# A change to a kernel

A Trainium2 kernel in Tile for eight cores. Each change is traced through the code before it is run; then its result is given, and at the end why.

## The inputs

From the reference program:

~~~python
D_MODEL = 1024
BATCH = 1
SEQ = 512
DEPTH = 1
SSD_HEADS = 16
SSD_HEAD_DIM = 64
SSD_INNER = SSD_HEADS * SSD_HEAD_DIM
SSD_GROUPS = 2
SSD_STATE = 128
SSD_CONV_DIM = SSD_INNER + 2 * SSD_GROUPS * SSD_STATE
CONV_WIDTH = 4
SSD_CHUNK = 128
ATT_HEADS = 8
ATT_KV_HEADS = 2
ATT_HEAD_DIM = 64
ATT_WIDTH = ATT_HEADS * ATT_HEAD_DIM
IDX_HEADS = 4
IDX_HEAD_DIM = 64
TOPK_MAX = 256
Q_BLOCK = 128
POOL_WINDOWS = (2, 4, 8, 16)
POOL_GROUPS = 4
POOL_GROUP_DIM = 128
POOL_WIDTH = POOL_GROUPS * POOL_GROUP_DIM
N_BRANCH = 3
FFN_HIDDEN = ((8 * D_MODEL // 3 + 255) // 256) * 256
EPS = 1e-6
IN_SIZES = (SSD_INNER, SSD_CONV_DIM, SSD_HEADS, ATT_WIDTH, ATT_KV_HEADS * ATT_HEAD_DIM, ATT_KV_HEADS * ATT_HEAD_DIM, IDX_HEADS * IDX_HEAD_DIM, IDX_HEAD_DIM, IDX_HEADS, POOL_WIDTH, N_BRANCH * D_MODEL)
kernel_name = "hybrid_ssd_dsa_pool_gated_block"
_first_inputs = setup_float32
_narrow_inputs = setup_float32
~~~

The reference program's inputs, by name, type and shape, before any split over the cores:

~~~text
x: bfloat16 [1, 512, 1024]
norm1_w: bfloat16 [1, 1024]
w_in: bfloat16 [1, 1024, 7252]
conv_w: bfloat16 [1, 4, 1536]
conv_b: bfloat16 [1, 1536]
dt_bias: bfloat16 [1, 16]
a_log: bfloat16 [1, 16]
d_skip: bfloat16 [1, 16]
ssd_norm_w: bfloat16 [1, 1024]
pool_w: bfloat16 [1, 4, 128, 128]
pool_scale: bfloat16 [1, 512]
w_up_ssd: bfloat16 [1, 1024, 1024]
w_up_attn: bfloat16 [1, 512, 1024]
w_up_pool: bfloat16 [1, 512, 1024]
w_out: bfloat16 [1, 1024, 1024]
norm2_w: bfloat16 [1, 1024]
w_ffn_in: bfloat16 [1, 1024, 5632]
w_ffn_out: bfloat16 [1, 2816, 1024]
final_norm_w: bfloat16 [1024]
~~~

## The kernel

This version passes the check below. Parts that the changes do not touch are left out, as marked.

~~~python
import concourse.bass as bass
import concourse.tile as tile
from concourse import mybir
F32 = mybir.dt.float32
BF = mybir.dt.bfloat16
ALU = mybir.AluOpType
ACTF = mybir.ActivationFunctionType
AX = mybir.AxisListType
ET = mybir.EngineType
D = 1024
T = 512
EPS = 1e-6
NEG = -1e30
Z0, X0, B0, C0, DT0, Q0, K0, V0, QI0, KI0, WI0, U0, G0 = (
    0, 1024, 2048, 2304, 2560, 2576, 3088, 3216, 3344, 3600, 3664, 3668, 4180)
FH = 2816
FS = FH // 8
MT = ((0, 128), (128, 128), (256, 96))
NB = 10
SEGO = (0, 512, 896, 1152)
def input_shard_spec():
    return {}
def kernel(tc, ins, outs):
    nc = tc.nc
    groups = [list(range(8))]
    x = ins["x"][0]
    w_in = ins["w_in"][0]
    out = outs[0][0]
    mm = nc.tensor.matmul
    vec_, act_, pool_ = nc.vector, nc.scalar, nc.gpsimd
    with (
        tc.manual_schedule(engines={ET.PE, ET.Activation, ET.DVE, ET.Pool, ET.SP}),
        tc.sbuf_pool(name="cst", bufs=1) as cst,
        tc.sbuf_pool(name="wts", bufs=1) as wts,
        tc.sbuf_pool(name="act", bufs=1) as act,
        tc.psum_pool(name="ps", bufs=6) as ps,
        tc.psum_pool(name="pt", bufs=2) as pt,
    ):
        def bank(name, dt=F32, n=512):
            return ps.tile([128, n], dt, name=name, tag="mm")
        def v8(p):
            return p[:].rearrange("p (m q) -> p m q", m=8)
        rG = act.tile([128, 8, 3, 64], BF, name="rG")
        rP = act.tile([128, 8, 64], BF, name="rP")
        rA2 = act.tile([128, 8, 64], BF, name="rA2")
        rE1 = act.tile([128, 3, 8, 64], BF, name="rE1")
        rE2 = act.tile([128, 2, 8, 64], BF, name="rE2")
        with tc.collective(replica_groups=groups, shared_outs=[rG[:], rP[:], rA2[:], rE1[:], rE2[:]], sems=6) as cc:
            sG, sP, sA2, sE1, sKV, sE2 = cc.sems
            def r128(v):
                return v.rearrange("(k p) -> k p", p=128)
            def wsl(c0, n):
                return w_in[:, bass.ds(c0, n)].rearrange("(k p) n -> p k n", p=128)
            chain = []
            def ld(o, i, after=None):
                d = nc.sync.dma_start(out=o, in_=i)
                prev = after if after is not None else (chain[-4] if len(chain) >= 4 else None)
                if prev is not None:
                    tc.add_manual_dep(d.ins, prev.ins.name, mybir.DependencyInfo(mybir.DependencyClass.Sync, mybir.DependencyReason.DATA),
                                      reason="queue depth")
                chain.append(d)
            def wld(name, c0, n, parts=2, after=None):
                t = wts.tile([128, 8, n], BF, name=name)
                src = wsl(c0, n)
                q = 8 // parts
                for i in range(parts):
                    ld(t[:, q * i:q * i + q, :], src[:, q * i:q * i + q, :], after)
                return t
            wqi = wts.tile([128, 8, 324], BF, name="wqi")
            xx = act.tile([128, 4, D], BF, name="xx")
            act_.dma_start(out=xx[:, 0, :], in_=x[0:128, :])
            w1r = cst.tile([8, 128], BF, name="w1r")
            act_.dma_start(out=w1r[:], in_=r128(ins["norm1_w"][0]))
            pid_sp = nc.sync.partition_id()
            pid_g = nc.gpsimd.partition_id()
            ug = pid_sp // 2
            x0 = act.tile([67, D], BF, name="x0")
            nc.sync.dma_start(out=x0[3:67, :], in_=x[bass.ds(pid_sp * 64, 64), :])
            nc.sync.dma_start(out=x0[0:3, :], in_=x[bass.ds((pid_sp + 7) % 8 * 64 + 61, 3), :])
            nc.sync.dma_start(out=xx[:, 1, :], in_=x[128:256, :])
            nc.sync.dma_start(out=wqi[:], in_=wsl(QI0, 324))
            for n in (2, 3):
                nc.sync.dma_start(out=xx[:, n, :], in_=x[128 * n:128 * n + 128, :])
            rows = cst.tile([26, 128], BF, name="rows")
            cw, cb = ins["conv_w"][0], ins["conv_b"]
            for j in range(4):
                nc.sync.dma_start(out=rows[4 + 4 * j:8 + 4 * j, :], in_=cw[j, 1024:1536].rearrange("(t c) -> t c", t=4))
            nc.sync.dma_start(out=rows[21:25, :], in_=cb[0, 1024:1536].rearrange("(t c) -> t c", t=4))
            nc.sync.dma_start(out=rows[0:4, :], in_=cw[:, bass.ds(pid_sp * 128, 128)])
            nc.sync.dma_start(out=rows[20:21, :], in_=cb[:, bass.ds(pid_sp * 128, 128)])
            nc.sync.dma_start(out=rows[25:26, :], in_=ins["pool_scale"][:, bass.ds(ug * 128, 128)])
            wBC = wts.tile([128, 8, 512], BF, name="wBC")
            bcs = wsl(B0, 512)
            for i in range(2):
                ld(wBC[:, 2 * i:2 * i + 2, :], bcs[:, 2 * i:2 * i + 2, :])
            h2 = cst.tile([128, 6], BF, name="h2")
            for i, nm in enumerate(("dt_bias", "a_log", "d_skip")):
                nc.sync.dma_start(out=h2[:, 2 * i:2 * i + 2], in_=ins[nm][:, bass.ds(pid_sp * 2, 2)].to_broadcast([128, 2]))
            zrow = cst.tile([128, T], BF, name="zrow")
            vec_.memset(zrow[:], 0.0)
            epsc = cst.tile([128, 1], F32, name="epsc")
            vec_.memset(epsc[:], EPS)
            oneb = cst.tile([128, 128], BF, name="oneb")
            vec_.memset(oneb[:], 1.0)
            onem = cst.tile([128, 128], BF, name="onem")
            vec_.memset(onem[:], 1.0 / D)
            def rsqrt(o, i, tmp):
                act_.activation(out=tmp, in_=i, func=ACTF.Sqrt, bias=epsc[:i.shape[0]])
                vec_.reciprocal(out=o, in_=tmp)
            def warm(n):
                p = pt.tile([128, T], F32, name="warm", tag="tr")
                for _ in range(n):
                    mm(p[:], lhsT=oneb[:], rhs=zrow[:], start=True, stop=True)
            one_f = cst.tile([128, 128], F32, name="one_f")
            pool_.memset(one_f[:], 1.0)
            idf = cst.tile([128, 128], F32, name="idf")
            pool_.affine_select(out=idf[:], in_=one_f[:], compare_op=ALU.is_equal, fill=0.0, base=0,
                                pattern=[[-1, 128]], channel_multiplier=1)
            idb = cst.tile([128, 128], BF, name="idb")
            pool_.tensor_copy(out=idb[:], in_=idf[:])
            tb = cst.tile([128, 2], F32, name="tb")
            act_.activation(out=tb[:, 0:1], in_=epsc[:], func=ACTF.Sqrt)
            ftab = cst.tile([67, 8], F32, name="ftab")
            pool_.memset(ftab[:], 1.0)
            pool_.memset(ftab[0:3, 0:1], 0.0)
            flag = cst.tile([67, 1], F32, name="flag")
            pool_.tensor_copy(out=flag[:], in_=ftab[:, bass.ds(pid_g, 1)])
            dup = cst.tile([128, 128], BF, name="dup")
            for a in range(2):
                dv = dup[64 * a:64 * a + 64, :].rearrange("k (b c l) -> k c b l", b=4, c=2)
                for b in range(2):
                    pool_.tensor_copy(out=dv[:, b], in_=idf[64 * a:64 * a + 64, 64 * a:64 * a + 64].rearrange("k (b l) -> k b l", b=4))
            qibd = act.tile([128, 2, 128], BF, name="qibd")
            pool_.memset(qibd[:], 0.0)
            which = cst.tile([1, 128], F32, name="which")
            pool_.iota(which[:].rearrange("p (b c l) -> p b c l", b=4, c=2), pattern=[[0, 4], [1, 2], [0, 16]], base=1, channel_multiplier=0,
                       allow_small_or_imprecise_dtypes=True)
            qrow = cst.tile([1, 128], F32, name="qrow")
            pool_.iota(qrow[:].rearrange("p (b c l) -> p b c l", b=4, c=2), pattern=[[16, 4], [0, 2], [1, 16]], base=0, channel_multiplier=0,
                       allow_small_or_imprecise_dtypes=True)
            qtab = cst.tile([1, 8], F32, name="qtab")
            pool_.iota(qtab[:], pattern=[[64, 8]], base=0, channel_multiplier=0, allow_small_or_imprecise_dtypes=True)
            pool_.tensor_scalar(out=qrow[:], in0=qrow[:], scalar1=qtab[:, bass.ds(pid_g, 1)], scalar2=None, op0=ALU.add)
            kpos = cst.tile([128, T], F32, name="kpos")
            pool_.iota(kpos[:], pattern=[[1, T]], base=0, channel_multiplier=0, allow_small_or_imprecise_dtypes=True)
            pows = cst.tile([128, NB], F32, name="pows")
            for i in range(NB):
                vec_.memset(pows[:, i:i + 1], 1.0625 * 3.0 ** -(i + 1))
            warm(8)
            ssq = act.tile([128, 5, 2], F32, name="ssq")
            rstd = act.tile([128, 5], F32, name="rstd")
            rms = act.tile([128, 5], F32, name="rms")
            def sq_act(src, n, c):
                jk = act.tile([128, D], BF, name="jk", tag="segd", bufs=2)
                act_.activation(out=jk[:src.shape[0], :src.shape[1]], in_=src, func=ACTF.Square, scale=1.0 / 32.0, accum_out=ssq[:src.shape[0], n, c:c + 1])
            def sq_vec(src, n, c):
                jk = act.tile([128, D], BF, name="jk", tag="segd", bufs=2)
                return vec_.scalar_tensor_tensor(out=jk[:src.shape[0], :src.shape[1]], in0=src, scalar=1.0 / D, in1=src,
                                          op0=ALU.mult, op1=ALU.mult, accum_out=ssq[:src.shape[0], n, c:c + 1])
            sq_act(x0[:, 0:512], 4, 0)
            sq_vec(x0[:, 512:], 4, 1)
            vec_.tensor_tensor(out=ssq[:67, 4, 0:1], in0=ssq[:67, 4, 0:1], in1=ssq[:67, 4, 1:2], op=ALU.add)
            act_.activation(out=rms[:67, 4:5], in_=ssq[:67, 4, 0:1], func=ACTF.Sqrt, bias=epsc[:67])
            sq_act(xx[:, 0, :], 0, 0)
            sq_act(xx[:, 1, :], 1, 0)
            xop = pt.tile([128, 8, 68], BF, name="xop", tag="tr")
            for k in range(8):
                nc.tensor.transpose(xop[:, k, 0:67], x0[:, k * 128:(k + 1) * 128], idb[:67, :67])
            vps = pt.tile([128, 64], BF, name="vps", tag="tr")
            nc.tensor.transpose(vps[:, 0:8], w1r[:, :], idb[:8, :8])
            w1 = cst.tile([128, 8], F32, name="w1")
            xoT = act.tile([128, 8, 64], BF, name="xoT")
            vec_.reciprocal(out=rstd[:67, 4:5], in_=rms[:67, 4:5])
            x0n = act.tile([67, D], BF, name="x0n", tag="L", bufs=2)
            vec_.tensor_scalar(out=x0n[:], in0=x0[:], scalar1=rstd[:67, 4:5], scalar2=flag[:], op0=ALU.mult, op1=ALU.mult)
            vec_.tensor_copy(out=w1[:], in_=vps[:, 0:8])
            vec_.tensor_copy(out=xoT[:], in_=xop[:, :, 3:67])
            warm(3)
            xwp = pt.tile([128, 8, 68], BF, name="xwp", tag="tr")
            for k in range(8):
                nc.tensor.transpose(xwp[:, k, 0:67], x0n[:, k * 128:(k + 1) * 128], idb[:67, :67])
            warm(1)
            xw = act.tile([128, 8, 68], BF, name="xw")
            for h in range(2):
                sl = slice(4 * h, 4 * h + 4)
                vec_.tensor_tensor(out=xw[:, sl, 0:67], in0=xwp[:, sl, 0:67], in1=w1[:, sl].unsqueeze(2).to_broadcast([128, 4, 67]), op=ALU.mult)
            xo = xw[:, :, 3:67]
            def rst(a):
                sl = slice(2 * a, 2 * a + 2)
                act_.activation(out=rms[:, sl], in_=ssq[:, sl, 0], func=ACTF.Sqrt, bias=epsc[:])
            def scale(a):
                sl = slice(2 * a, 2 * a + 2)
                vec_.reciprocal(out=rstd[:, sl], in_=rms[:, sl])
                for n in (2 * a, 2 * a + 1):
                    vec_.tensor_scalar(out=xx[:, n, :], in0=xx[:, n, :], scalar1=rstd[:, n:n + 1], scalar2=None, op0=ALU.mult)
            rst(0)
            sq_act(xx[:, 2, :], 2, 0)
            sq_act(xx[:, 3, :], 3, 0)
            rst(1)
            sE1t = act.tile([128, 3, 64], BF, name="sE1t")
            e1 = bank("e1")
            for a in range(2):
                for k in range(8):
                    mm(e1[64 * a:64 * a + 64, 0:64], lhsT=wqi[:, k, 256:320], rhs=xo[:, k, :], start=(k == 0), stop=(k == 7))
            e1c = vec_.tensor_copy(out=sE1t[:, 0, :], in_=e1[:, 0:64])
            cc.remote_dma_broadcast_einops(rE1[:, 0], sE1t[:, 0], remote_sem=sE1, repeat="R P F -> S P R F")
            scale(0)
            for i in (2, 3):
# ... lines 209 to 217 left out
            wi = act.tile([128, 2], F32, name="wi")
            vec_.tensor_copy(out=wi[0:64, :], in_=qip[0:64, 128:132:2])
            vec_.tensor_copy(out=wi[64:128, :], in_=qip[64:128, 129:132:2])
            wx = wld("wx", pid_sp * 128 + X0, 128)
            wkv = wts.tile([128, 8, 386], BF, name="wkv")
            ld(wkv[:, :, 256:258], wsl(pid_sp * 2 + DT0, 2))
            for h in range(2):
                ld(wkv[:, 4 * h:4 * h + 4, 258:386], wsl(ug * 128 + U0, 128)[:, 4 * h:4 * h + 4, :])
            for h in range(2):
                ld(wkv[:, 4 * h:4 * h + 4, 0:256], wsl(K0, 256)[:, 4 * h:4 * h + 4, :])
            rows2 = cst.tile([24, 128], BF, name="rows2")
            for i, nm in enumerate((ins["norm2_w"][0], ins["final_norm_w"], ins["ssd_norm_w"][0])):
                nc.sync.dma_start(out=rows2[8 * i:8 * i + 8, :], in_=r128(nm))
            wq = wts.tile([128, 8, 512], BF, name="wq", tag="wq")
            for h in range(4):
                ld(wq[:, 2 * h:2 * h + 2, :], wsl(Q0, 512)[:, 2 * h:2 * h + 2, :])
            wz = wld("wz", pid_sp * 128 + Z0, 128)
            pw = wts.tile([128, 128], BF, name="pw")
            nc.sync.dma_start(out=pw[:], in_=ins["pool_w"][0].rearrange("g c d -> (g c) d")[bass.ds(ug * 128, 128), :])
            wg = wld("wg", pid_sp * 384 + G0, 384, 4)
            wpa = wts.tile([128, 8, D], BF, name="wpa")
            for h in range(4):
# ... lines 240 to 245 left out
            def wfull(name, src):
                t = wts.tile([128, 8, D], BF, name=name)
                for q in range(8):
                    ld(t[:, q, :], src[128 * q:128 * q + 128, :])
                return t
            wus = wfull("wus", ins["w_up_ssd"][0])
            wo = wfull("wo", ins["w_out"][0])
            wfi = wts.tile([128, 8, 2, FS], BF, name="wfi")
            wfo = wts.tile([128, 3, D], BF, name="wfo", tag="wq")
            def ldfi(q, after=None):
                for ab in (1, 0):
                    ld(wfi[:, 4 * q:4 * q + 4, ab, :],
                       ins["w_ffn_in"][0][512 * q:512 * q + 512, bass.ds(pid_sp * FS + ab * FH, FS)].rearrange("(k p) n -> p k n", p=128), after)
            def ldfo(after):
                for i, (o, n) in enumerate(MT):
                    ld(wfo[:n, i, :], ins["w_ffn_out"][0][bass.ds(pid_sp * FS + o, n), :], after)
            ldfi(0)
            ldfi(1)
            xT = act.tile([128, 8, T], BF, name="xT", tag="R8")
            xtp = [ps.tile([128, 2, T], BF, name="xtp", tag="mm") for _ in range(4)]
            warm(2)
            wcp = pt.tile([128, 64], F32, name="wcp", tag="tr")
            mm(wcp[:, 0:1], lhsT=which[0:1, :], rhs=one_f[0:1, 0:1], start=True, stop=True)
            mm(wcp[:, 1:2], lhsT=qrow[0:1, :], rhs=one_f[0:1, 0:1], start=True, stop=True)
            wcol = cst.tile([128, 2], F32, name="wcol")
            act_.copy(out=wcol[:], in_=wcp[:, 0:2])
            cmask = cst.tile([128, 512], BF, name="cmask")
# ... lines 273 to 275 left out
            vps2 = pt.tile([128, 64], BF, name="vps2", tag="tr")
            nc.tensor.transpose(vps2[:, 0:26], rows[:, :], idb[:26, :26])
            vec = cst.tile([128, 26], F32, name="vec")
            act_.copy(out=vec[:], in_=vps2[:, 0:26])
            pad = act.tile([128, T + 3], BF, name="pad")
            pool_.memset(pad[:, 0:3], 0.0)
            diag = act.tile([128, 20, 128], BF, name="diag")
# ... lines 283 to 291 left out
            etp = pt.tile([128, 128], BF, name="etp", tag="tr")
            nc.tensor.transpose(etp[:], dup[:], idb[:])
            et = cst.tile([128, 128], BF, name="et")
# ... lines 295 to 299 left out
            def xev(b):
                for k in (2 * b, 2 * b + 1):
                    if b % 2:
                        act_.activation(out=xT[:, k, :], in_=xtp[b][:, k % 2, :], func=ACTF.Copy, scale=w1[:, k:k + 1])
                    else:
                        vec_.tensor_scalar(out=xT[:, k, :], in0=xtp[b][:, k % 2, :], scalar1=w1[:, k:k + 1], scalar2=None, op0=ALU.mult)
            xev(0)
            xev(1)
            xev(3)
            cc.wait_inc(sE1, 16, acquire=[rE1[:, 0]])
            kiT = rE1[:, 0].rearrange("p r f -> p (r f)")
            rs = []
            for i in range(2):
                sp = bank("sp")
                mm(sp[:], lhsT=qibd[:, i, :], rhs=kiT, start=True, stop=True)
                r = act.tile([128, T], BF, name=f"relu{i}")
                vec_.tensor_scalar(out=r[:], in0=sp[:], scalar1=0.0, scalar2=wi[:, i:i + 1], op0=ALU.max, op1=ALU.mult)
                rs.append(r)
            def proj(w, name, n=128):
                p = bank(name)
                for k in range(8):
                    mm(p[:n, :], lhsT=w(k), rhs=xT[:, k, :], start=(k == 0), stop=(k == 7))
                return p
            sE2t = act.tile([128, 8, 2, 64], BF, name="sE2t")
            def bc(t):
                p = bank("bc")
                for k in range(8):
                    mm(p[:, 0:67], lhsT=wBC[:, k, 128 * t:128 * t + 128], rhs=xw[:, k, 0:67], start=(k == 0), stop=(k == 7))
                bp = act.tile([128, 67], BF, name=f"bp{t}")
                act_.copy(out=bp[:], in_=p[:, 0:67])
                return bp
            def bconv(t, bp):
                p = bank("bcv")
                for j in range(4):
                    mm(p[:, 0:64], lhsT=diag[:, 4 + 4 * j + t, :], rhs=bp[:, j:j + 64], start=(j == 0), stop=(j == 3))
                gsl = slice(4 * (t % 2), 4 * (t % 2) + 4)
                act_.activation(out=sE2t[:, gsl, t // 2, :], in_=p[:, 0:64].unsqueeze(1).to_broadcast([128, 4, 64]), func=ACTF.Silu,
                                bias=vec[:, 21 + t:22 + t])
# ... lines 338 to 340 left out
            score = act.tile([128, T], F32, name="score")
# ... lines 342 to 346 left out
            amask = act.tile([128, T], BF, name="amask")
            def search():
                mnx = act.tile([128, 4], F32, name="mnx")
# ... lines 350 to 353 left out
                stp = act.tile([128, NB], F32, name="stp")
                off = act.tile([128, NB], F32, name="off")
                vec_.tensor_scalar(out=stp[:], in0=pows[:], scalar1=mnx[:, 2:3], scalar2=None, op0=ALU.mult)
                vec_.tensor_scalar(out=off[:], in0=stp[:], scalar1=wcol[:, 0:1], scalar2=None, op0=ALU.mult)
                lo = act.tile([128, NB + 1], F32, name="lo")
                up = act.tile([128, NB + 1], F32, name="up")
                own = act.tile([128, NB + 1], F32, name="own")
                md = act.tile([128, NB + 1], F32, name="md")
                cnt = act.tile([128, NB], F32, name="cnt")
                oth = act.tile([128, NB], F32, name="oth")
# ... lines 364 to 367 left out
                ge = act.tile([128, T], BF, name="ge")
# ... lines 369 to 386 left out
            def tick(n):
                for _ in range(2 * n):
                    next(se, None)
            tri = cst.tile([128, 512], BF, name="tri")
# ... lines 391 to 393 left out
            neg = cst.tile([128, 128], BF, name="neg")
# ... lines 395 to 398 left out
            xdt = act.tile([128, 2, 4, 128], BF, name="xdt")
            pool_.memset(xdt[:], 0.0)
            qbd = act.tile([128, 4, 128], BF, name="qbd")
            pool_.memset(qbd[:], 0.0)
            dcol = act.tile([128, 1], F32, name="dcol")
            pool_.tensor_copy(out=dcol[0:64, :], in_=h2[0:64, 4:5])
            pool_.tensor_copy(out=dcol[64:128, :], in_=h2[64:128, 5:6])
            wins = cst.tile([128, 4], F32, name="wins")
            for i in range(4):
                pool_.memset(wins[:, i:i + 1], float(2 << i))
            win = cst.tile([128, 1], F32, name="win")
            pool_.tensor_copy(out=win[:], in_=wins[:, bass.ds(pid_g // 2, 1)])
            dif = cst.tile([128, 144], F32, name="dif")
            pool_.iota(dif[:], pattern=[[1, 144]], base=0, channel_multiplier=-1, allow_small_or_imprecise_dtypes=True)
            inw = cst.tile([128, 144], F32, name="inw")
# ... lines 414 to 416 left out
            cnts = cst.tile([128, 2], F32, name="cnts")
# ... lines 418 to 420 left out
            pbd = cst.tile([128, 2, 144], BF, name="pbd")
            dcn = cst.tile([128, 128], F32, name="dcn")
# ... lines 423 to 426 left out
            ict = cst.tile([128, 17], F32, name="ict")
# ... lines 428 to 434 left out
            for t in range(2):
                cc.remote_dma_broadcast_einops(rE2[:, t], sE2t[:, :, t, :], remote_sem=sE2, rearrange="R P S F -> S P R F")
            us = act.tile([128, 4, 128], BF, name="us")
            dt = act.tile([128, 4, 2], F32, name="dt")
            vps_ = []
            def du(c):
                vp = bank("vp")
                for k in range(8):
                    mm(vp[:, 0:130], lhsT=xT[:, k, c * 128:(c + 1) * 128], rhs=wkv[:, k, 256:386], start=(k == 0), stop=False)
                mm(vp[:, 0:2], lhsT=idb[:], rhs=h2[:, 0:2], start=False, stop=True)
                vps_.append(vp)
# ... lines 446 to 448 left out
            xs = act.tile([128, T], BF, name="xs")
# ... lines 450 to 455 left out
            ea = act.tile([128, 2], F32, name="ea")
            act_.activation(out=ea[:], in_=h2[:, 2:4], func=ACTF.Exp)
            ah = act.tile([128, 4, 2], BF, name="ah")
# ... lines 459 to 462 left out
            tp = pt.tile([128, T], BF, name="tpx", tag="tr")
            for c in range(4):
                nc.tensor.transpose(tp[:, c * 128:(c + 1) * 128], xs[:, c * 128:(c + 1) * 128], idb[:])
            vps3 = pt.tile([128, 64], BF, name="vps3", tag="tr")
            nc.tensor.transpose(vps3[:, 0:24], rows2[:, :], idb[:24, :24])
            vec2 = cst.tile([128, 24], F32, name="vec2")
            act_.copy(out=vec2[:], in_=vps3[:, 0:24])
            w2h = act.tile([128, 8], F32, name="w2h")
            pool_.tensor_scalar(out=w2h[:], in0=vec2[:, 0:8], scalar1=0.5, scalar2=None, op0=ALU.mult)
            id2 = cst.tile([128, 128], BF, name="id2")
            pool_.tensor_scalar(out=id2[:], in0=idf[:], scalar1=2.0, scalar2=None, op0=ALU.mult)
            xsT = act.tile([128, T], BF, name="xsT")
# ... lines 475 to 493 left out
            for t in (1, 2):
                cc.remote_dma_broadcast_einops(rE1[:, t], sE1t[:, t], remote_sem=sKV, repeat="R P F -> S P R F")
            acp = bank("acp")
            acv = acp[:, 0:8].rearrange("p (c j) -> p c j", c=4)
# ... lines 498 to 501 left out
            nac = act.tile([128, 16], F32, name="nac")
# ... lines 503 to 505 left out
            def seg(j):
                ab = bank("ab")
                for c in range(4):
                    mm(ab[:, 128 * c:], lhsT=ah[:, c, j:j + 1].to_broadcast([128, 128]), rhs=tri[:, :T - 128 * c], start=(c == 0), stop=(c == 3))
                abs_.append(ab)
                ad = bank("ad")
                for c in range(4):
                    mm(ad[:, 128 * c:128 * c + 128], lhsT=ah[:, c, j:j + 1].to_broadcast([128, 128]), rhs=tri[:, 0:128], start=(c == 0), stop=False)
                mm(ad[:].rearrange("p (b l) -> p b l", b=4), lhsT=idb[:], rhs=neg[:].unsqueeze(1).to_broadcast([128, 4, 128]), start=False, stop=True)
                segs.append(ad[:].rearrange("p (b l) -> p b l", b=4))
            def decay(j):
                ab, segd = abs_[j], segs[j]
                L = act.tile([128, 1280], BF, name="L", tag="L", bufs=2)
                for b in range(3):
                    o, n = SEGO[b], T - 128 * b
                    act_.activation(out=L[:, o + 128:o + n], in_=ab[:, 128 * b + 128:], func=ACTF.Exp, scale=-1.0, bias=nacs[:, b, j:j + 1])
                for b in range(4):
                    o = SEGO[b]
                    act_.activation(out=L[:, o:o + 128], in_=segd[:, b, :], func=ACTF.Exp, scale=-1.0, bias=nacl[:, b, j:j + 1])
                Ls.append(L)
            tick(5)
            icr = cst.tile([128, 17], F32, name="icr")
# ... lines 528 to 535 left out
            plb = act.tile([128, T], BF, name="plb")
            act_.activation(out=plb[:, 16:], in_=pp[:, 16:], func=ACTF.Copy, scale=icr[:, 16:17])
            seg(1)
            cc.wait_inc(sE2, 32, acquire=[rE2[:]])
            BT, CT = [rE2[:, t].rearrange("p r f -> p (r f)") for t in range(2)]
            cbt = act.tile([128, 1280], BF, name="cbt")
            cbps = []
            def cb_(bs):
                p = pt.tile([128, T], F32, name="cbp", tag="tr")
                o, w = 0, []
                for b in bs:
                    n = T - 128 * b
                    mm(p[:, o:o + n], lhsT=BT[:, b * 128:(b + 1) * 128], rhs=CT[:, b * 128:], start=True, stop=True)
                    w.append((cbt[:, SEGO[b]:SEGO[b] + n], p[:, o:o + n]))
                    o += n
                for d, s in w:
                    act_.copy(out=d, in_=s)
# ... lines 553 to 555 left out
            th = act.tile([128, T], BF, name="th")
# ... lines 557 to 559 left out
            sGt = act.tile([128, 8, 3, 64], BF, name="sGt")
            def gatep(b):
                return proj(lambda k: wg[:, k, 128 * b:128 * b + 128], "gp")
            def gatee(b, p):
                act_.activation(out=sGt[:, :, b, :], in_=p[:].rearrange("p (s f) -> p s f", s=8), func=ACTF.Tanh, scale=0.5)
            tick(3)
            vec_.tensor_tensor(out=plb[:, 0:16], in0=pp[:, 0:16], in1=icr[:, 0:16], op=ALU.mult)
            sPt = act.tile([128, 8, 64], BF, name="sPt")
            mp = bank("mp")
            mm(mp[:], lhsT=pw[:], rhs=plb[:], start=True, stop=True)
            act_.activation(out=sPt[:], in_=mp[:].rearrange("p (s f) -> p s f", s=8), func=ACTF.Copy, scale=vec[:, 25:26])
            cc.remote_dma_broadcast_einops(rP[:], sPt[:], remote_sem=sP, rearrange="R P S F -> S P R F")
            gp0 = gatep(0)
            gatee(0, gp0)
            sz = act.tile([128, T], BF, name="sz")
            cc.wait_inc(sKV, 32, acquire=[rE1[:, 1:3]])
            kT = rE1[:, 1].rearrange("p r f -> p (r f)")
            att = act.tile([128, 8, T], BF, name="att", tag="xx")
# ... lines 578 to 587 left out
            for i in range(4):
                mx = act.tile([128, 4], F32, name=f"mx{i}")
# ... lines 590 to 594 left out
            vtp = pt.tile([128, T], BF, name="vtp", tag="tr")
            for c in range(4):
                nc.tensor.transpose(vtp[:, c * 128:(c + 1) * 128], rE1[:, 2, 2 * c:2 * c + 2].rearrange("p r f -> p (r f)"), idb[:])
            v2 = act.tile([128, 4, 128], BF, name="v2")
# ... lines 599 to 607 left out
            def prob(i):
                vec_.reciprocal(out=mxs[i][:, 2:3], in_=mxs[i][:, 1:2])
                pn = act.tile([128, T], BF, name=f"pn{i}", tag="pn", bufs=2)
                vec_.tensor_scalar(out=pn[:], in0=prs[i], scalar1=mxs[i][:, 2:3], scalar2=None, op0=ALU.mult)
                tp = pt.tile([128, T], BF, name="tpp", tag="tr")
                for c in range(4):
                    nc.tensor.transpose(tp[:, c * 128:(c + 1) * 128], pn[:, c * 128:(c + 1) * 128], idb[:])
                return tp[:].rearrange("p (c q) -> p c q", c=4)
            gp2 = gatep(2)
            tvs = [prob(0), prob(1)]
            y1 = act.tile([128, T], F32, name="y1")
            vec_.scalar_tensor_tensor(out=y1[:], in0=xs[:], scalar=dcol[:], in1=yp[:], op0=ALU.mult, op1=ALU.add)
            sA2t = act.tile([128, 8, 64], BF, name="sA2t")
            vec_.scalar_tensor_tensor(out=sA2t[:].rearrange("p s f -> p (s f)"), in0=y1[:], scalar=0.5, in1=sz[:], op0=ALU.mult, op1=ALU.mult)
            cc.remote_dma_broadcast_einops(rA2[:], sA2t[:], remote_sem=sA2, rearrange="R P S F -> S P R F")
            gatee(2, gp2)
            cc.remote_dma_broadcast_einops(rG[:].rearrange("p r t f -> p r (t f)"), sGt[:].rearrange("p r t f -> p r (t f)"),
                                           remote_sem=sG, rearrange="R P S F -> S P R F")
            vec_.tensor_copy(out=pT[:, :, 0, :], in_=tvs[0])
            vec_.tensor_copy(out=pT[:, :, 1, :], in_=tvs[1])
            act_.activation(out=tb[:, 1:2], in_=epsc[:], func=ACTF.Sqrt)
            cc.wait_inc(sP, 16, acquire=[rP[:]])
            u1 = bank("u1")
            for m in range(8):
                for k in range(4):
                    mm(v8(u1)[:, m, :], lhsT=wup[:, k, m * 128:(m + 1) * 128], rhs=rP[:, 2 * k, :], start=(k == 0), stop=(k == 3))
            tvs.append(prob(2))
            tvs.append(prob(3))
            cc.wait_inc(sA2, 16, acquire=[rA2[:]])
            nsq = act.tile([128, 8, 64], BF, name="nsq", tag="sq")
            act_.activation(out=nsq[:], in_=rA2[:], func=ACTF.Square)
            act_.copy(out=pT[:, :, 2, :], in_=tvs[2])
            vec_.tensor_copy(out=pT[:, :, 3, :], in_=tvs[3])
            ya = act.tile([128, 4, 64], BF, name="ya")
            def bq(r):
                return r[:].unsqueeze(1).to_broadcast([128, 8, 64])
            def bm(c0):
                return vec2[:, c0:c0 + 8].unsqueeze(2).to_broadcast([128, 8, 64])
            yw = act.tile([128, 8, 64], BF, name="yw")
            pool_.tensor_tensor(out=yw[:], in0=rA2[:], in1=bm(16), op=ALU.mult)
            nyp = bank("nyp")
            for k in range(8):
                mm(nyp[:, 0:64], lhsT=onem[:], rhs=nsq[:, k, :], start=(k == 0), stop=(k == 7))
            ry = act.tile([128, 64], F32, name="ry")
            nya = act.tile([128, 64], F32, name="nya")
            rsqrt(ry[:], nyp[:, 0:64], nya[:])
            u0s = []
            def u0m(h):
                u0 = bank("u0")
                u0v = u0[:, 0:256].rearrange("p (m q) -> p m q", m=4)
                for m in range(4):
                    for k in range(8):
                        mm(u0v[:, m, :], lhsT=wus[:, k, (4 * h + m) * 128:(4 * h + m + 1) * 128], rhs=yw[:, k, :], start=(k == 0), stop=(k == 7))
                u0s.append(u0v)
            u0m(0)
            cc.wait_inc(sG, 16, acquire=[rG[:]])
            gv = rG[:].rearrange("p r t f -> p (r t) f")
            m1 = act.tile([128, 8, 64], F32, name="m1")
            m2 = act.tile([128, 8, 64], F32, name="m2", tag="segd", bufs=2)
            m3 = act.tile([128, 8, 64], F32, name="m3")
            g0 = act.tile([128, 8, 64], F32, name="g0", tag="score")
            mg = act.tile([128, 8, 64], BF, name="mg")
            vec_.scalar_tensor_tensor(out=g0[:], in0=gv[:, 0:8], scalar=1.0, in1=bq(ry), op0=ALU.add, op1=ALU.mult)
            vec_.scalar_tensor_tensor(out=m1[:], in0=gv[:, 16:24], scalar=1.0, in1=v8(u1), op0=ALU.add, op1=ALU.mult)
            ops = [bank("op") for _ in range(2)]
            for i in range(4):
                for c in range(4):
                    mm(ops[i // 2][:, 128 * (i % 2):128 * (i % 2) + 128], lhsT=v2[:, c, :], rhs=pT[:, c, i, :], start=(c == 0), stop=(c == 3))
            for i, f in enumerate((act_.copy, vec_.tensor_copy)):
                for a in range(2):
                    f(out=ya[64 * a:64 * a + 64, 2 * i:2 * i + 2, :],
                      in_=ops[i][64 * a:64 * a + 64, 0:256].rearrange("p (i q) -> p i q", i=2)[:, :, 64 * a:64 * a + 64])
            u0m(1)
            for h in range(2):
                sl = slice(4 * h, 4 * h + 4)
                vec_.tensor_tensor(out=m3[:, sl], in0=u0s[h], in1=g0[:, sl], op=ALU.mult)
                pool_.tensor_tensor(out=m1[:, sl], in0=m1[:, sl], in1=m3[:, sl], op=ALU.add)
            hv = []
            for h in range(2):
                sl = slice(4 * h, 4 * h + 4)
                u2 = bank("u2")
                u2v = u2[:, 0:256].rearrange("p (m q) -> p m q", m=4)
                for m in range(4):
                    for k in range(4):
                        mm(u2v[:, m, :], lhsT=wua[:, k, (4 * h + m) * 128:(4 * h + m + 1) * 128], rhs=ya[:, k, :], start=(k == 0), stop=(k == 3))
                vec_.scalar_tensor_tensor(out=m2[:, sl], in0=gv[:, 8 + 4 * h:12 + 4 * h], scalar=1.0, in1=u2v, op0=ALU.add, op1=ALU.mult)
                vec_.tensor_tensor(out=mg[:, sl], in0=m1[:, sl], in1=m2[:, sl], op=ALU.add)
            for q in range(2):
                hp = bank("hp")
                hv.append(hp[:, 0:256].rearrange("p (m q) -> p m q", m=4))
                mm(hp[:, 0:256], lhsT=id2[:], rhs=xoT[:, 4 * q:4 * q + 4, :].rearrange("p m q -> p (m q)"), start=True, stop=False)
            hT = act.tile([128, 8, 64], F32, name="hT")
            hw = act.tile([128, 8, 64], BF, name="hw")
        rHt = wts.tile([128, 2, 8, 4, 64], BF, name="rHt", tag="wBC")
        rH = [rHt[:, q] for q in range(2)]
        rR = act.tile([128, 8, 64], F32, name="rR", tag="y1")
        rC = [wts.tile([128, 8, 4, 64], BF, name=f"rC{i}", tag=("wg", "wkv")[i]) for i in range(2)]
        rOb = wts.tile([128, 8, 1024], BF, name="rOb", tag="wpa")
        rO = [rOb[0:64, 4 * q:4 * q + 4].rearrange("p a (b c) -> p (a b) c", b=2) for q in range(2)]
        with tc.collective(replica_groups=groups, shared_outs=[rH[0], rH[1], rR[:], rC[0][:], rC[1][:], rO[0], rO[1]], sems=7) as cc:
            sH0, sH1, sR, sC0, sC1, sO0, sO1 = cc.sems
            for kh, q in ((0, 0), (0, 1), (1, 0), (1, 1)):
                for m in range(4):
                    for k in range(4 * kh, 4 * kh + 4):
                        mm(hv[q][:, m, :], lhsT=wo[:, k, (4 * q + m) * 128:(4 * q + m + 1) * 128], rhs=mg[:, k, :],
                           start=False, stop=(k == 7 and m == 3))
            for q in range(2):
                sl = slice(4 * q, 4 * q + 4)
                hs = vec_.tensor_tensor(out=hw[:, sl], in0=hv[q], in1=w2h[:, sl].unsqueeze(2).to_broadcast([128, 4, 64]), op=ALU.mult)
                cc.remote_dma_broadcast_einops(rH[q].rearrange("p r k f -> p r (k f)"), hw[:, sl].rearrange("p k f -> p (k f)"),
                                               remote_sem=(sH0, sH1)[q], repeat="R P F -> S P R F")
            ldfo(hs)
            n2q = act.tile([128, 8, 64], BF, name="n2q", tag="sq")
            n2p = bank("n2p")
            for q in range(2):
                sl = slice(4 * q, 4 * q + 4)
                act_.activation(out=n2q[:, sl], in_=hv[q], func=ACTF.Square, scale=0.5)
            for k in range(8):
                mm(n2p[:, 0:64], lhsT=onem[:], rhs=n2q[:, k, :], start=(k == 0), stop=(k == 7))
            r2 = act.tile([128, 64], F32, name="r2")
            n2a = act.tile([128, 64], F32, name="n2a")
            rsqrt(r2[:], n2p[:, 0:64], n2a[:])
            cc.remote_dma_broadcast_einops(rR[:], r2[:], remote_sem=sR, repeat="R P F -> S P R F")
            for q in range(2):
                sl = slice(4 * q, 4 * q + 4)
                vec_.tensor_scalar(out=hT[:, sl], in0=hv[q], scalar1=0.5, scalar2=None, op0=ALU.mult)
            warm(6)
            act_.activation(out=tb[:, 1:2], in_=epsc[:], func=ACTF.Silu)
            rRf = rR[:].rearrange("p r f -> p (r f)")
            fb = [bank("pab") for _ in range(6)]
            for q in range(2):
                cc.wait_inc((sH0, sH1)[q], 16, acquire=[rH[q]])
                for i, (o, n) in enumerate(MT):
                    for ab in (1, 0):
                        for k in range(4):
                            mm(fb[2 * i + ab][:n, :], lhsT=wfi[:, 4 * q + k, ab, o:o + n], rhs=rH[q][:, :, k, :],
                               start=(q == 0 and k == 0), stop=(q == 1 and k == 3))
            cc.wait_inc(sR, 16, acquire=[rR[:]])
            acts, bns, ans, sls = [], [], [], []
            for i, (o, n) in enumerate(MT):
                bns.append(act.tile([128, T], BF, name=f"bn{i}", tag=f"bn{i}"))
                ans.append(act.tile([128, T], F32, name="an", tag="segd", bufs=2))
                sls.append(act.tile([128, T], BF, name=f"sl{i}", tag="pn", bufs=2))
                acts.append(act.tile([128, T], BF, name=f"ac{i}", tag=f"relu{i}" if i < 2 else "ge"))
            def evb(i):
                o, n = MT[i]
                vec_.tensor_tensor(out=bns[i][:n, :], in0=fb[2 * i + 1][:n, :], in1=rRf[:n, :], op=ALU.mult)
            def eva(i):
                o, n = MT[i]
                vec_.tensor_tensor(out=ans[i][:n, :], in0=fb[2 * i][:n, :], in1=rRf[:n, :], op=ALU.mult)
                act_.activation(out=sls[i][:n, :], in_=ans[i][:n, :], func=ACTF.Silu)
            def prod(i):
                n = MT[i][1]
                vec_.tensor_tensor(out=acts[i][:n, :], in0=sls[i][:n, :], in1=bns[i][:n, :], op=ALU.mult)
            evb(0)
            eva(0)
            evb(1)
            prod(0)
            eva(1)
            evb(2)
            prod(1)
            eva(2)
            prod(2)
            sCb = act.tile([128, 2, 8, 4, 64], BF, name="sCb", tag="R8")
            for q in range(2):
                sCt = sCb[:, q]
                fo = [bank("fo") for _ in range(4)]
                for ii in ((0, 1), (2,)):
                    for m in range(4):
                        for i in ii:
                            o, n = MT[i]
                            mm(fo[m][:], lhsT=wfo[:n, i, (4 * q + m) * 128:(4 * q + m + 1) * 128], rhs=acts[i][:n, :], start=(i == 0), stop=(i == 2))
                for m in range(4):
                    pv = fo[m][:].rearrange("p (s f) -> p s f", s=8)
                    if m % 2:
                        vec_.tensor_copy(out=sCt[:, :, m, :], in_=pv)
                    else:
                        act_.copy(out=sCt[:, :, m, :], in_=pv)
                cc.remote_dma_broadcast_einops(rC[q][:].rearrange("p r k f -> p r (k f)"), sCt.rearrange("p r k f -> p r (k f)"),
                                               remote_sem=(sC0, sC1)[q], rearrange="R P S F -> S P R F")
            act_.activation(out=tb[:, 1:2], in_=epsc[:], func=ACTF.Sqrt)
            h3 = act.tile([128, 8, 64], F32, name="h3", tag="m1")
            h3w = act.tile([128, 8, 64], BF, name="h3w")
            sq3 = act.tile([128, 8, 64], BF, name="sq3", tag="sq")
            s3p = bank("s3p")
            op = pt.tile([64, D], BF, name="opt", tag="tr")
            for q in range(2):
                cc.wait_inc((sC0, sC1)[q], 16, acquire=[rC[q][:]])
                fp = bank("fp")
                for r in range(8):
                    mm(fp[:, 0:256], lhsT=idb[:], rhs=rC[q][:, r].rearrange("p k f -> p (k f)"), start=(r == 0), stop=(r == 7))
                sl8 = slice(4 * q, 4 * q + 4)
                vec_.tensor_tensor(out=h3[:, sl8, :], in0=fp[:, 0:256].rearrange("p (k f) -> p k f", k=4), in1=hT[:, sl8, :], op=ALU.add)
                act_.activation(out=sq3[:, sl8, :], in_=h3[:, sl8, :], func=ACTF.Square)
                vec_.tensor_tensor(out=h3w[:, sl8, :], in0=h3[:, sl8, :], in1=bm(8)[:, sl8, :], op=ALU.mult)
                if q == 0:
                    warm(6)
                for k in range(4 * q, 4 * q + 4):
                    mm(s3p[:64, 0:1], lhsT=sq3[:, k, :], rhs=onem[:, 0:1], start=(k == 0), stop=(k == 7))
                for m in range(4 * q, 4 * q + 4):
                    nc.tensor.transpose(op[:, m * 128:(m + 1) * 128], h3w[:, m, :], idb[:])
            r3 = act.tile([64, 2], F32, name="r3")
            rsqrt(r3[:, 1:2], s3p[:64, 0:1], r3[:, 0:1])
            sOt = act.tile([64, D], BF, name="sOt")
            act_.activation(out=sOt[:, 0:512], in_=op[:, 0:512], func=ACTF.Copy, scale=r3[:, 1:2])
            vec_.tensor_scalar(out=sOt[:, 512:], in0=op[:, 512:], scalar1=r3[:, 1:2], scalar2=None, op0=ALU.mult)
            ov = out.rearrange("(r p) (q d) -> p r q d", p=64, q=2)
            for q in range(2):
                cc.remote_dma_broadcast_einops(rO[q], sOt[:, 512 * q:512 * q + 512], remote_sem=(sO0, sO1)[q], repeat="R P F -> S P R F")
            for q in range(2):
                cc.wait_inc((sO0, sO1)[q], 16, acquire=[rO[q]])
                nc.sync.dma_start(out=ov[:, :, q, :], in_=rO[q])
~~~

## The check

Each version is built for the chip and then run in the instruction-level simulator with its race detector on. The run must end, and the outputs must be finite and agree with the reference within bounds. A version can fail by a data race, a semaphore race, a deadlock, NaN or inf, wrong values, a read of memory that it has not written, or a refusal by the build. The simulator fills memory that was never written with NaN and refuses most reads of bytes that still belong to an earlier tile. Tile gives a tile its slot at its first write; tiles of one tag take their slots in the order in which the code first writes them, while other ready work may be reordered; a deadlock over slots is found when the kernel is built.

## Change 1, to the kernel above

~~~diff
--- before.py
+++ after.py
@@ -1,5 +1,6 @@
 import concourse.bass as bass
 import concourse.tile as tile
+from concourse.libnrt import PhysicalAddress, get_dma_mask_from_physical, logical_to_physical_core_id
 from concourse import mybir
 F32 = mybir.dt.float32
 BF = mybir.dt.bfloat16
@@ -812,8 +813,17 @@
             act_.activation(out=sOt[:, 0:512], in_=op[:, 0:512], func=ACTF.Copy, scale=r3[:, 1:2])
             vec_.tensor_scalar(out=sOt[:, 512:], in0=op[:, 512:], scalar1=r3[:, 1:2], scalar2=None, op0=ALU.mult)
             ov = out.rearrange("(r p) (q d) -> p r q d", p=64, q=2)
-            for q in range(2):
-                cc.remote_dma_broadcast_einops(rO[q], sOt[:, 512 * q:512 * q + 512], remote_sem=(sO0, sO1)[q], repeat="R P F -> S P R F")
-            for q in range(2):
-                cc.wait_inc((sO0, sO1)[q], 16, acquire=[rO[q]])
-                nc.sync.dma_start(out=ov[:, :, q, :], in_=rO[q])
+            for arm in tc.SwitchCoreId([mybir.EngineType.Pool], n=128):
+                rank = arm.logical % 8
+                phys = [logical_to_physical_core_id(arm.logical - rank + r, arm.node_id_4, trn_type="TRN2") for r in range(8)]
+                mask = [get_dma_mask_from_physical(ph, phys[0]) for ph in phys]
+                to = PhysicalAddress.from_phys(phys[0], node_id=arm.node_id_4)
+                for q in range(2):
+                    cc.remote_dma(rO[q][:, rank], sOt[:, 512 * q:512 * q + 512], remote_sem=(sO0, sO1)[q], pid=to.pnc,
+                                  routing_id=to.rid, dma_engine_mask=mask[rank])
+                if rank == 0:
+                    for q in range(2):
+                        cc.wait_inc((sO0, sO1)[q], sum(m.bit_count() for m in mask), acquire=[rO[q]])
+            with tc.If(pid_sp == 0):
+                for q in range(2):
+                    nc.sync.dma_start(out=ov[:, :, q, :], in_=rO[q])
~~~

### Trace

1. The diff by hunk.
   - Hunk 1 imports `PhysicalAddress`, `get_dma_mask_from_physical` and `logical_to_physical_core_id`. It touches no memory.
   - Hunk 2 removes two broadcasts of `sOt` into `rO[q]`, two 16-count waits on `sO0`/`sO1`, and two unconditional stores to `ov`.
   - It adds a 128-arm switch on Pool. Each arm issues two `cc.remote_dma` into `rO[q][:, rank]` of the group's first core, and a rank 0 arm also waits.
   - It adds `tc.If(pid_sp == 0)` around the two SP stores.
   - Tags, slots, PSUM banks and the semaphore count `sems=7` are unchanged.

2. Shapes. `rOb` is [128, 8, 1024] BF.
   - `rO[q] = rOb[0:64, 4 * q:4 * q + 4].rearrange("p a (b c) -> p (a b) c", b=2)` is [64, 8, 512].
   - `rO[q][:, rank]` is therefore [64, 512], and `sOt[:, 512 * q:512 * q + 512]` is [64, 512] too. Both are BF in SBUF with a contiguous last dim.
   - For q=0, rank 0 gives a=0, b=0, columns 0:512. Rank 3 gives a=1, b=1, columns 512:1024. Rank 7 gives a=3, b=1.
   - For q=1, a starts at 4.
   - The 16 destinations are disjoint. Each lies inside the tile, and partitions 0 to 63 are moved through dim 0 only. The operands are legal for a DMA.

3. Core arithmetic in the arms.
   - Logical 0: rank 0, list 0..7, destination `phys[0]` is logical 0.
   - Logical 3: rank 3, `3 - 3 + r` gives 0..7, the same destination.
   - Logical 7: rank 7, again 0..7.
   - Logical 127: rank 7, list 120..127, destination 120.
   - Each aligned group of eight sends to its own first core, which matches one replica group `list(range(8))` when that group starts on a multiple of eight. Every sender uses its own rank as the slot, so slot r holds rows 64r to 64r+63.

4. Does the store still place those rows correctly? `ov = out.rearrange("(r p) (q d) -> p r q d", p=64, q=2)` puts slot r, partition p at row 64r+p and half q at columns 512q onward. `op` holds [64 tokens, 1024] for the sender's own tokens, and `sOt` scales it. The old broadcast with `"R P F -> S P R F"` also put the sender's index in the second dim. The placement is the same as before.

5. Can the wait pass early, or never? The old form used `16` for eight senders, so two increments came from each.
   - Now the sender of rank r passes `dma_engine_mask=mask[rank]`, where `mask[r]` is derived from `(phys[r], phys[0])`.
   - Rank 0 waits for `sum(m.bit_count() for m in mask)`, built from the same function and the same pair for every r.
   - The Trainium skill's DMA page says each participating engine posts its own +1 after its data, and that only the full count means everything has landed. One increment per mask bit makes the total exactly the sum, whatever each mask holds.
   - Two bits each would give 16, which agrees with the old constant. A smaller subset cannot reach the full sum. `sO0` and `sO1` remain separate, so q=1 traffic cannot fill q=0's count.
   - How `cc.remote_dma` turns a mask into increments is not printed. Nothing printed contradicts this count.

6. Does a nonzero rank wait for something that never comes? The `if rank == 0:` is resolved while each arm is built. Ranks 1 to 7 send twice and leave the arm, and no increment from a peer on their `sO0`/`sO1` is due. No wait there can hang. Rank 0 receives from all eight, itself included, because every arm executes the two sends before any wait. Its own sends precede its waits on Pool, so the order cannot form a cycle.

7. Can a send overwrite live data on core 0? `rOb` takes the tag of `wpa`.
   - Before sending O, each core passes `cc.wait_inc((sC0, sC1)[q], 16, acquire=[rC[q][:]])` for both q, because `sOt` depends on `op`, `h3w`, `h3` and `fp`.
   - Core 0 contributes to rC only after its FFN matmuls. These follow the gather of rH, which is built from `mg` and therefore comes after all the up-projections.
   - The last weight reads of the old slot are therefore ordered before any peer's O send. The collective also declares `rO[0], rO[1]` in `shared_outs`.

8. Who writes `sOt` before the sends? `act_.activation(out=sOt[:, 0:512]...)` and `vec_.tensor_scalar(out=sOt[:, 512:]...)` write it. The switch is on Pool and reads both halves, so it depends on ACT and on DVE. The two writers read one PSUM tile `op` on two engines, but that pair is unchanged and Tile serialises same-bank pairs of two engines within a tensor.

9. Is the SP store ordered after the arrival? The wait now runs in the Pool arm with `acquire=[rO[q]]`, and the SP store follows the switch in code and reads `rO[q]`. The acquire is an access of that tile, so a dependency from Pool's block to SP carries the order. On core 0 the Pool block ends only after both full counts. On the other cores the If is not taken, so no SP access of the unfilled `rO` occurs.

10. Is the condition legal? `pid_sp = nc.sync.partition_id()` is an SP value, and the only instructions in the If are `nc.sync.dma_start`. The runtime comparison has the form of a conditional block. Neither the switch nor the If opens a slot: no tile is first written in them, and the collective closes after them.

11. What do cores 1 to 7 leave in `out`? Before, every core stored all 512 rows. Now `with tc.If(pid_sp == 0):` makes core 0 the only writer.
    - `ov` on core 0 is complete: 64 × 8 × 512 for each q, twice, is 512 × 1024.
    - A checker that compares the output copy of each core would meet unwritten memory on seven of them, which the simulator fills with NaN.
    - The printed text of the check speaks of "the outputs" and does not say per core, so this stays open. `outs[0][0]` on core 0 is whole and right.

12. Weighing. Shapes, slot indices, semaphore totals, slot reuse and the order from Pool to SP all close. The riskiest new access is the SP read of `rO[q]` after a wait that moved into a Pool arm, and `acquire=[rO[q]]` with the full mask sum closes it. The remaining risks are the seven cores with no store, which would show as NaN, and the builder's handling of the If and the switch. The final gather looks complete on the one core that publishes it, so the forecast is a pass with real doubt.

Verdict before the run: it passes the check (chance of passing: 60 in 100).

### Result

The version passed the check.

## Why change 1 passed

A near version read memory that it had not written, or went out of bounds:

~~~text
concourse.bass_interp.WorkerFailure: Worker process crashed during simulation: 2 (exit code 1), 3 (exit code 1), 4 (exit code 1), 5 (exit code 1), 6 (exit code 1), 7 (exit code 1)
Worker 2 raised RuntimeError: Attempt to read data for sbuf tensor rOb_1227 (id: 148) accessed memory that's potentially conflicting with
- wpa_354 (line 239, id: 57)
(The other workers' errors are in this exception's `raised`, and on stderr.)
~~~

From that version to this one:

~~~diff
--- before.py
+++ after.py
@@ -825,4 +825,5 @@
                     for q in range(2):
                         cc.wait_inc((sO0, sO1)[q], sum(m.bit_count() for m in mask), acquire=[rO[q]])
-            for q in range(2):
-                nc.sync.dma_start(out=ov[:, :, q, :], in_=rO[q])
+            with tc.If(pid_sp == 0):
+                for q in range(2):
+                    nc.sync.dma_start(out=ov[:, :, q, :], in_=rO[q])
~~~

The change turns an all-to-all exchange into a gather on the group's first core, so only that core's `rO` is ever filled. The easiest place to break is the pair of stores that read `rO[q]`. `with tc.If(pid_sp == 0):` keeps them right: the core that receives eight slots is the only one that reads them.

The near version differs only in lacking that line. There the stores ran on every core. Workers 2 to 7 are named as crashed, and worker 2's message says that a read of `rOb` met bytes potentially conflicting with `wpa`. Both tiles carry tag `wpa`, and on that core nothing had written `rOb` over the old weights. The rule, that most reads of bytes still belonging to an earlier tile are refused, comes from the stated check, and the message shows this read refused.

On core 0 the order comes from `acquire=[rO[q]]`. `cc.wait_inc` executes nothing by default. It declares a count, and this core's later accesses of `rO[q]` wait for it. The stores stand after the join, so they wait for the largest total over the arms, the full `sum(m.bit_count() for m in mask)`. The senders use the same masks, and separate `sO0` and `sO1` keep the halves apart.

On a chip. No chip run of this version is shown, and a pass in the simulator leaves that open.

The trace in hindsight. The forecast was right. Steps 3, 5 and 9 decided it: slots, totals, and the reads confined to core 0.

Step 9 is false in "The wait now runs in the Pool arm" and "On core 0 the Pool block ends only after both full counts": by default the wait executes nothing and holds no engine; the SP read itself waits through `acquire=`. Step 9's "a dependency from Pool's block to SP carries the order" and step 12's "the order from Pool to SP" rest on the same mistake, and step 6's "Its own sends precede its waits on Pool" falls likewise.

Step 11's doubt, "would meet unwritten memory on seven of them", is settled for this check: seven cores without a store still pass. Step 5's guess at increments per mask bit is borne out by the pass. In the near version, the failure was a refused read of bytes potentially conflicting with `wpa`; no NaN was reported.

To carry over. When a broadcast to all cores becomes a gather on one, check that every read of the receive buffer is confined to the receiving core, and that its announced total equals what all senders' engine masks add.
